# A change to a kernel

A Trainium2 kernel in raw Bass. Each change is traced through the code before it is run; then its result is given, and at the end why.

## The inputs

From the reference program:

~~~python
D_MODEL = 1024
BATCH = 1
SEQ = 512
DEPTH = 1
DEC_BATCH = 1
DEC_SEQ = 256
PAST_LEN = 128
D_MIX = D_MODEL
ATTN_WIDTH = D_MIX // 2
POOL_WIDTH = D_MIX - ATTN_WIDTH
V_HEAD_DIM = 128
MLA_HEADS = ATTN_WIDTH // V_HEAD_DIM
QK_NOPE_DIM = 128
QK_ROPE_DIM = 64
QK_DIM = QK_NOPE_DIM + QK_ROPE_DIM
Q_LORA_RANK = 384
KV_LORA_RANK = 256
ROPE_THETA = 10000.0
Q_BLOCK = 128
POOL_WINDOWS = (2, 4, 8, 16)
N_POOL_GROUPS = len(POOL_WINDOWS)
POOL_CH = POOL_WIDTH // N_POOL_GROUPS
IN_WIDTH = Q_LORA_RANK + KV_LORA_RANK + QK_ROPE_DIM + POOL_WIDTH
N_GROUPS = 4
EXPERTS_PER_GROUP = 8
N_EXPERTS = N_GROUPS * EXPERTS_PER_GROUP
TOP_K = 2
EXPERT_HIDDEN = 256
EPS = 1e-6
kernel_name = "hymba_mla_pool_hmoe_encoder"
_drawn_inputs = setup_inputs
def setup_inputs(seed: int = 0) -> dict:
    key = jax.random.key(seed)
    ks = jax.random.split(key, 22)
    f32 = jnp.float32
    def nrm(k, shape, fan_in):
        return jax.random.normal(k, shape, f32) * (fan_in ** -0.5)
    def gain(k, shape):
        return 1.0 + 0.1 * jax.random.normal(k, shape, f32)
    return {
        "x_prompt": jax.random.normal(ks[0], (BATCH, SEQ, D_MODEL), f32),
        "x_sample": jax.random.normal(ks[1], (DEC_BATCH, DEC_SEQ, D_MODEL), f32),
        "g_attn_norm": gain(ks[2], (DEPTH, D_MODEL)),
        "w_in": nrm(ks[3], (DEPTH, D_MODEL, IN_WIDTH), D_MODEL),
        "g_q_lat": gain(ks[4], (DEPTH, Q_LORA_RANK)),
        "g_kv_lat": gain(ks[5], (DEPTH, KV_LORA_RANK)),
        "w_uq": nrm(ks[6], (DEPTH, Q_LORA_RANK, MLA_HEADS * QK_DIM), Q_LORA_RANK),
        "w_ukv": nrm(ks[7], (DEPTH, KV_LORA_RANK, MLA_HEADS * (QK_NOPE_DIM + V_HEAD_DIM)), KV_LORA_RANK),
        "g_q_head": gain(ks[8], (DEPTH, QK_DIM)),
        "g_k_head": gain(ks[9], (DEPTH, QK_DIM)),
        "w_pool": nrm(ks[10], (DEPTH, N_POOL_GROUPS, POOL_CH, POOL_CH), POOL_CH),
        "pool_scale": gain(ks[11], (DEPTH, POOL_WIDTH)),
        "w_out": nrm(ks[12], (DEPTH, D_MIX, D_MODEL), D_MIX),
        "g_ffn_norm": gain(ks[13], (DEPTH, D_MODEL)),
        "w_group_router": nrm(ks[14], (DEPTH, D_MODEL, N_GROUPS), D_MODEL),
        "b_group_router": 0.01 * jax.random.normal(ks[15], (DEPTH, N_GROUPS), f32),
        "w_expert_router": nrm(ks[16], (DEPTH, D_MODEL, N_EXPERTS), D_MODEL),
        "b_expert_router": 0.01 * jax.random.normal(ks[17], (DEPTH, N_EXPERTS), f32),
        "w_gate": nrm(ks[18], (DEPTH, N_EXPERTS, D_MODEL, EXPERT_HIDDEN), D_MODEL),
        "w_up": nrm(ks[19], (DEPTH, N_EXPERTS, D_MODEL, EXPERT_HIDDEN), D_MODEL),
        "w_down": nrm(ks[20], (DEPTH, N_EXPERTS, EXPERT_HIDDEN, D_MODEL), EXPERT_HIDDEN),
    }
def setup_inputs(seed=0):
    import zlib
    import numpy as np
    out = dict(_drawn_inputs(seed))
    spreads = {}
    factors = {'g_q_lat': 3.152,
     'g_q_head': 3.731,
     'g_k_head': 3.481,
     'b_group_router': 46.914,
     'b_expert_router': 4.928}
    for name, (base, spread) in spreads.items():
        noise = np.random.default_rng([zlib.crc32(name.encode()), seed]).standard_normal(out[name].shape)
        drawn = base * np.exp(spread * noise) if base else spread * noise
        out[name] = __import__('jax').numpy.asarray(drawn.astype(out[name].dtype))
    for name, factor in factors.items():
        out[name] = (out[name] * factor).astype(out[name].dtype)
    return out
~~~

## The kernel

This version passes the check below. Parts that the changes do not touch are left out, as marked.

~~~python
from contextlib import ExitStack
import numpy as np
import concourse.bass as bass
from concourse import mybir
from concourse.alu_op_type import AluOpType as ALU
F32 = mybir.dt.float32
F32R = mybir.dt.float32r
BF16 = mybir.dt.bfloat16
I32 = mybir.dt.int32
U32 = mybir.dt.uint32
ACT = mybir.ActivationFunctionType
AX = mybir.AxisListType
P = 128
D = 1024
KD = D // P
SEQS = (512, 256)
T = sum(SEQS)
NT = T // P
FIRST = (0, SEQS[0] // P)
TILES = tuple(s // P for s in SEQS)
H = 4
DN, DR, DV = 128, 64, 128
DQK = DN + DR
RQ, RKV = 384, 256
KQ, KKV = RQ // P, RKV // P
NU = 512
NG, GC = 4, 128
# ... lines 28 to 31 left out
EG, EPG = 4, 8
E = EG * EPG
FH = 256
LANE = 64
PAIRS = E // 2
PASSES = T // LANE
# ... lines 38 to 40 left out
SCALE = float(DQK) ** -0.5
BIG = 1e30
C_ID, C_LTRI, C_IOTA = 0, P, 2 * P
# ... lines 44 to 46 left out
def host_constants():
# ... lines 48 to 56 left out
    rope = np.concatenate([cos, sin, cos, sin], -1).astype(np.float32)
# ... lines 58 to 68 left out
        for kind in range(3):
# ... lines 70 to 73 left out
    tokens = (np.arange(P)[:, None] + P * np.arange(NT)[None, :]).astype(np.int32)
    slots = np.broadcast_to((T + np.arange(2 * LANE))[None, :, None], (PASSES, 2 * LANE, PAIRS))
    slots = np.ascontiguousarray(slots.reshape(-1, 1).astype(np.int32))
    zeros = np.zeros((P, D), np.float32)
# ... lines 78 to 84 stand in the diff
        def sem(name):
            return ctx.enter_context(nc.semaphore(name))
        def region(size, *groups):
            got = []
            for group in groups:
                with ExitStack() as one:
                    used = 0
                    for name, shape, dt in group:
                        got.append(one.enter_context(nc.sbuf_tensor(name, shape, dt)))
                        used += (int(np.prod(shape[1:])) * (2 if dt == BF16 else 4) + 31) // 32 * 32
                    assert used <= size, (group[0][0], used, size)
            hold = group[0][0] + "_region"
# ... lines 97 to 110 stand in the diff
            W_BYTES,
            [("expert_w1", [P, 2, 3, 2 * D], F32)],
# ... lines 113 to 115 left out
        (qT, kT, w_in_hi, o_hi, pool_hi, w_out_hi, pool_lo0, w2, xT, s_act, hid, hT) = region(
            2 * H * T * 4 + KD * IN_W * 4,
            [("qT", [P, H, T], F32), ("kT", [P, H, T], F32), ("w_in_hi", [P, KD, IN_W], F32R)],
            [("o_hi", [P, H, T], F32R), ("pool_hi", [P, NG, T], F32R), ("w_out_hi", [P, KD, D], F32R),
# ... lines 120 to 134 stand in the diff
            [("w_uq_hi", [P, KQ, H * DQK], F32R), ("w_ukv_sb", [P, KKV, H * (DN + DV)], F32),
             ("x_sb", [P, 2, D], F32), ("aT_hi", [P, KD, P], F32R),
# ... lines 137 to 154 left out
        V_ATTN, V_Q, V_KV, V_NOPE, V_POOL = 0, KD, KD + KQ, KD + KQ + KKV, KD + KQ + KKV + 2
        ps = ctx.enter_context(nc.psum_tensor("ps", [P, 8, 512], F32))
        ident = consts[:, C_ID:C_ID + P]
# ... lines 158 to 162 left out
        gains_in, setup_dram = sem("gains_in"), sem("setup_dram")
# ... lines 164 to 167 left out
        x_res_in, g_ffn_in = sem("x_res_in"), sem("g_ffn_in")
# ... lines 169 to 185 left out
        s_ready, row_max, neg_max, exp_done, recip_done, p_done, p_tr = (
            sem(n) for n in ("s_ready", "row_max", "neg_max", "exp_done", "recip_done", "p_done", "p_tr"))
# ... lines 188 to 194 stand in the diff
        wts_done, val_done, slot_a_done, slot_b_done, slot_mm = (
# ... lines 196 to 202 stand in the diff
                self.o = o
                self.gathered = [sem(f"{prefix}gathered{b}") for b in range(3 if o == 0 else 1)]
                self.x_tr, self.x_act, self.x_dve = sem(prefix + "x_tr"), sem(prefix + "x_act"), sem(prefix + "x_dve")
                self.gu_mm, self.silu_done = sem(prefix + "gu_mm"), sem(prefix + "silu_done")
                self.gate_done, self.hid_done = sem(prefix + "gate_done"), sem(prefix + "hid_done")
                self.h_tr, self.hT_done, self.y_mm = sem(prefix + "h_tr"), sem(prefix + "hT_done"), sem(prefix + "y_mm")
                self.y_act, self.y_dve, self.added = sem(prefix + "y_act"), sem(prefix + "y_dve"), sem(prefix + "added")
        main, over = PassSignals("main_", 0), PassSignals("more_", 1)
# ... lines 211 to 222 left out
        def load_pair(sp, j, b, parts=range(6)):
            for n in parts:
                what, lane = n // 2, n % 2
                if n >= 3:
                    sp.wait_ge(part_in[n - 3], 16 * (j + 1))
                elif not (isinstance(j, int) and j == 0):
                    sp.wait_ge(part_in[n + 3], 16 * j)
                name, k = ("w_gate", "w_up", "w_down")[what], 2 if what == 2 else KD
                src = a[name][0, bass.ds(PAIRS * lane + j, 1)].rearrange("e (p k) f -> p (e k f)", k=k)
                sp.dma_start(weights[b][:, lane, what, :], src).then_inc(part_in[n], 16)
# ... lines 233 to 261 left out
        def pT_copy(eng, m, u):
# ... lines 263 to 267 left out
            dst = pT[:, u, 0:TILES[s], qt * P:(qt + 1) * P]
            src = ps[:, 4 + u, 0:SEQS[s]].rearrange("p (c t) -> p c t", c=TILES[s])
# ... lines 270 to 276 left out
        def o_copy(eng, m, u):
            eng.wait_ge(pv_done, 2 * last_of_head.index(m) + u + 1)
            place, n, h = o_place(m)
            if u == 0:
                eng.activation(o_hi[:, h, place], ps[:, 6, 0:n], ACT.Copy).then_inc(o_act, 1)
            else:
                eng.tensor_copy(o_hi[:, h + 1, place], ps[:, 7, 0:n]).then_inc(o_dve, 1)
        def o_split(dve, m):
            g = last_of_head.index(m)
            place, n, h = o_place(m)
            for u, high_done in ((1, o_dve), (0, o_act)):
# ... lines 288 to 294 stand in the diff
            def load_x(i):
# ... lines 296 to 299 left out
                sp.dma_start(w_in_raw[:, k, :], a["w_in"][0, k * P:(k + 1) * P, :]).then_inc(w_row_in[k], 16)
# ... lines 301 to 313 stand in the diff
                small += [(g_rope[:, 2 * n, :], g.partition_broadcast(P)),
                          (g_rope[:, 2 * n + 1, 0:half], g[:, half:DR].partition_broadcast(P)),
                          (g_rope[:, 2 * n + 1, half:DR], g[:, 0:half].partition_broadcast(P))]
            with nc.allow_non_contiguous_dma(reason="a few hundred short rows"):
# ... lines 318 to 326 stand in the diff
                load_x(i)
# ... lines 328 to 337 left out
            for k in range(KD):
                if k >= 3:
                    sp.wait_ge(w_out_lo_done, k - 2)
# ... lines 341 to 379 stand in the diff
            sp.reg_mov(more, 0)
            def refill(j, b):
                todo = sp.value_load(counts_i[0:1, 3, bass.ds(j - 3, 1)], min_val=0, max_val=PASSES - 1)
                sp.reg_add(more, more, todo)
                passes = sp.snap(more)
                def used(kind):
                    sp.wait_ge(kind(main), j - 2)
                    sp.wait_ge(kind(over), passes)
# ... lines 388 to 397 left out
        def _(pe):
            def x_transposes(i):
# ... lines 400 to 403 left out
                for k in range(KD):
                    mm = pe.transpose(ps[:, k // 4, (k % 4) * P:(k % 4 + 1) * P], x_sb[:, i % 2, k * P:(k + 1) * P], ident)
                    if k % 4 == 3:
                        mm.then_inc(x_tr, 1)
            def split_product(dst, ks, l_hi, l_lo, r_hi, r_lo, first=True, last=True, lo_ready=None):
# ... lines 409 to 413 left out
                for k in ks:
                    mm = pe.matmul(dst, l_lo(k), r_hi(k), start=False, stop=(last and k == ks[-1]))
# ... lines 416 to 605 left out
            def out_part(i, n, pool_part):
# ... lines 607 to 616 left out
                mm = split_product(dst, range(H, KD), lambda k: pool_hi[:, k - H, t],
# ... lines 618 to 620 left out
            def h_transposes(i, half):
# ... lines 622 to 624 left out
                for k in range(4):
                    c = half * 512 + k * P
                    mm = pe.transpose(ps[:, 4, k * P:(k + 1) * P], h_sb[:, i % 2, c:c + P], ident)
                mm.then_inc(a2_tr, 1)
            def logits(i, half):
# ... lines 630 to 635 left out
                for k in range(4 * half, 4 * half + 4):
                    mm = pe.matmul(ps[:, 7, 0:EG + E], a2T[:, k, :], w_router[:, k, :], start=(k == 0), stop=(k == KD - 1))
                if half == 1:
                    mm.then_inc(lg_mm, 1)
            def ranks(i):
                pe.wait_ge(mask_done, i + 1)
                if i >= 1:
                    pe.wait_ge(pos_done, i)
                pe.matmul(ps[:, 6, 0:E], ones_bf, m_sum[:, 0, :], start=True, stop=False)
# ... lines 645 to 653 stand in the diff
                out_part(i, 0, False)
# ... lines 655 to 672 left out
            slots(NT - 1)
            pe.wait_ge(pos_done, NT)
            pe.matmul(ps[:, 6, 128:128 + E], ones_bf, m_sum[:, 0, :], start=True, stop=True).then_inc(total_mm, 1)
            pe.wait_ge(counts_done, 1)
# ... lines 677 to 684 stand in the diff
                pe.wait_ge(q.x_dve, n + 1)
                for g in range(2):
                    if q is main:
                        for lane in range(2):
                            pe.wait_ge(part_in[2 * g + lane], 16 * (n + 1))
                    for k in range(KD):
                        for lane in range(2):
                            r = slice(lane * LANE, (lane + 1) * LANE)
                            mm = pe.matmul(ps[r, 2, g * FH:(g + 1) * FH], xT[:, q.o, k, r], w_gu(b, lane, k, g),
                                           start=(k == 0), stop=(k == KD - 1))
                mm.then_inc(q.gu_mm, 1)
            def hidden_transposes(q, n):
                pe.wait_ge(q.hid_done, n + 1)
                for k in range(2):
                    mm = pe.transpose(ps[:, 3, k * P:(k + 1) * P], hid[:, q.o, k, :], ident)
                mm.then_inc(q.h_tr, 1)
            def down(q, b, n):
                pe.wait_ge(q.hT_done, n + 1)
                for half in range(2):
                    for k in range(2):
                        for lane in range(2):
                            r = slice(lane * LANE, (lane + 1) * LANE)
                            mm = pe.matmul(ps[r, 4 + half, :], hT[:, q.o, k, r], w_dn(b, lane, k, half),
# ... lines 708 to 733 left out
        def _(act):
# ... lines 735 to 767 left out
            for i in range(NT):
                S = stats[:, i, :]
# ... lines 770 to 814 left out
            for m, (s, hp, qt) in enumerate(units):
                n = SEQS[s]
                for u in range(2):
# ... lines 818 to 821 left out
                    act.activation(p_sb[:, w % 4, 0:n], ps[:, 2 * (m % 2) + u, 0:n], ACT.Exp, bias=a_stat[:, w % 4, 1:2],
                                   scale=SCALE, accum_out=a_stat[:, w % 4, 2:3]).then_inc(exp_done, 1)
# ... lines 824 to 848 left out
            def square_h(i, half):
                act.wait_ge(h_done, 2 * i + half + 1)
                if i >= 1:
                    act.wait_ge(h_rstd, i)
                act.activation(h_junk[:, half * 512:(half + 1) * 512], h_sb[:, i % 2, half * 512:(half + 1) * 512], ACT.Square,
                               scale=1.0 / 32.0, accum_out=route_f[:, 400 + half:401 + half]).then_inc(h_sq, 1)
            def hT_out(i, half):
                act.wait_ge(a2_tr, 2 * i + half + 1)
                if i >= 1:
# ... lines 858 to 877 stand in the diff
                    route_exps(i - 1)
                hT_out(i, 0)
# ... lines 880 to 918 stand in the diff
            run_pairs(act, pair)
        @block.vector
        def _(dve):
            steps = {"rope": 0, "route": 0}
            def link(kind, signal, ins):
                steps[kind] += 1
                ins.then_inc(signal, 1)
                dve.wait_ge(signal, steps[kind])
# ... lines 927 to 957 left out
                link("rope", rope_step, dve.tensor_tensor(t[:, 1, :, half:DR], x[:, :, 0:half], hi, ALU.mult))
# ... lines 959 to 969 left out
            for i in range(NT):
                S = stats[:, i, :]
                pt = i - FIRST[0 if i < FIRST[1] else 1]
                cT_copy(i)
                if i == 0:
# ... lines 975 to 979 left out
                    dve.wait_ge(gains_in, 16 * N_GAINS)
                    for n in range(4):
# ... lines 982 to 987 stand in the diff
                    aT_low(i + 1)
                if i >= 1:
                    dve.wait_ge(r_tr, i)
                    dve.tensor_copy(rT[:, :, (i - 1) * P:i * P], ps[:, 7, :].rearrange("p (n t) -> p n t", n=4)).then_inc(rT_done, 1)
                dve.wait_ge(q_sq, i + 1)
                dve.tensor_reduce(S[:, 12:16], junk[:, 0:H * DQK].rearrange("t (h w) -> t h w", h=H), AX.X, ALU.add).then_inc(q_ss, 1)
# ... lines 994 to 1060 left out
                                             scalar=gains[:, V_POOL + g:V_POOL + g + 1], in1=pool_hi[:, g, place].bitcast(F32),
                                             op0=ALU.mult, op1=ALU.subtract).then_inc(mix_done, 1)
            RF = route_f
            dve.wait_ge(d_mm, NG)
            dve.memset(RF[:, 128:136], -3e38).then_inc(bf_set, 1)
            dve.wait_ge(g_ffn_in, 48)
            def residual(i, n):
                if n == 0:
# ... lines 1069 to 1087 stand in the diff
                dve.wait_ge(lg_mm, i + 1)
                dve.wait_ge(h_rstd, i + 1)
# ... lines 1090 to 1107 left out
                step(dve.max(RF[:, 144:152], RF[:, 192:192 + E]))
                dve.tensor_tensor(RF[:, 178:179], RF[:, 145:146], RF[:, 144:145], ALU.subtract).then_inc(exp_in, 1)
                step(dve.max_index(route_u[:, 8:16], RF[:, 144:152], RF[:, 192:192 + E]))
                step(dve.tensor_copy(RF[:, 182:184], route_u[:, 8:10]))
# ... lines 1112 to 1118 stand in the diff
                dve.tensor_scalar(RF[:, 188:189], RF[:, 182:183], float(PAIRS), float(LANE), ALU.is_ge, ALU.mult)
                step(dve.tensor_scalar(RF[:, 189:190], RF[:, 182:183], float(PAIRS), float(LANE * PAIRS - PAIRS), ALU.is_ge, ALU.mult))
            def route_weights(i):
# ... lines 1122 to 1134 stand in the diff
                dve.wait_ge(mask_done, i + 1)
                rank = ps[:, 6, 0:E]
                for c in range(2):
                    ins = dve.tensor_tensor_reduce(out=RF[:, 320 + E * c:320 + E * (c + 1)], in0=RF[:, 224 + E * c:224 + E * (c + 1)],
# ... lines 1139 to 1150 left out
            def table_place(i):
# ... lines 1152 to 1160 left out
                dve.tensor_tensor(m_sum[:, 0, :], m_sum[:, 0, :], m_sum[:, 1, :], ALU.add).then_inc(pos_done, 1)
            for i in range(NT):
# ... lines 1163 to 1166 left out
                residual(i, 1)
                if i >= 1:
# ... lines 1169 to 1176 stand in the diff
            table_place(NT - 1)
            dve.wait_ge(slot_mm, NT)
            for lane in range(2):
                r = slice(lane * LANE, (lane + 1) * LANE)
                dve.tensor_scalar(idx_all[r, 0:PAIRS], ps[r, 5, PAIRS * lane:PAIRS * (lane + 1)], spare_row[r], None,
                                  ALU.add).then_inc(idx_done, 1)
# ... lines 1183 to 1189 stand in the diff
            c = RF[0:1, 224:224 + E]
            link("route", route_step, dve.tensor_copy(c, ps[0:1, 6, 128:128 + E]))
# ... lines 1192 to 1195 left out
            dve.tensor_scalar(counts_i[0:1, 3, :], counts_i[0:1, 0, :], 6, None, ALU.arith_shift_right).then_inc(counts_done, 1)
            dve.wait_ge(counts_done, 1)
            dve.wait_ge(idx_done, 5)
# ... lines 1199 to 1216 stand in the diff
                dve.wait_ge(q.h_tr, n + 1)
                dve.tensor_copy(hT[:, q.o, :, :], ps[:, 3, 0:FH].rearrange("p (k t) -> p k t", k=2)).then_inc(q.hT_done, 1)
            def y_copy(q, n, buf):
                dve.wait_ge(q.y_mm, n + 1)
                y_free(dve, q, n)
                dve.tensor_copy(y_sb[:, buf, 512:1024], ps[:, 5, :]).then_inc(q.y_dve, 1)
# ... lines 1223 to 1243 left out
        def _(pool):
            steps = [0]
            def step(ins):
# ... lines 1247 to 1252 stand in the diff
            def x_part(i):
                S = stats[:, i, :]
# ... lines 1255 to 1259 left out
            for i in range(NT):
                S = stats[:, i, :]
# ... lines 1262 to 1280 left out
            for k in range(KD):
                pool.wait_ge(w_out_hi_done, k + 1)
# ... lines 1283 to 1288 stand in the diff
                    pool.indirect_dma_start(
                        out=slot_table, out_offset=bass.IndirectOffsetOnAxis(ap=idx_pos[:, i, c:c + 1], axis=0),
                        in_=tok_ids[:, i:i + 1], in_offset=None).then_inc(slots_stored, 16)
            def h_part(i):
                pool.wait_ge(h_sq, 2 * (i + 1))
                step(pool.tensor_scalar(route_f[:, 402:403], route_f[:, 400:401], EPS, route_f[:, 401:402], ALU.add, ALU.add))
                pool.tensor_tensor(route_f[:, 404 + i:405 + i], route_f[:, 402:403], neg_half[:, 0:1], ALU.pow).then_inc(h_rstd, 1)
            for i in range(NT):
# ... lines 1297 to 1312 stand in the diff
            def more_gathers():
                gather(more_rows[:, :], table, idx_now[:, 6:7], over.gathered[0])
                gather(more_gate[:, :], gate_table, idx_now[:, 6:7], over.gathered[0])
# ... lines 1316 to 1319 left out
            def set_idx(col, j):
                pool.tensor_copy(idx_now[:, col:col + 1], idx_all[:, bass.ds(j, 1)]).then_inc(idx_set, 1)
            def gather_pair(j, b, count):
                set_idx(b, j)
                ready((idx_set, count))
# ... lines 1325 to 1331 stand in the diff
                    pool.dma_start(idx_now[:, 6:7], src[bass.ds(p, 1), :, bass.ds(j, 1)].rearrange("a s c -> (a s) c")).then_inc(over_idx_in, 16)
# ... lines 1333 to 1336 left out
            def first_more_gather(j):
                todo = pool.value_load(counts_i[0:1, 3, bass.ds(j, 1)], min_val=0, max_val=PASSES - 1)
                with pool.If(todo > 0):
                    pool.tensor_copy(idx_now[:, 6:7], idx_more[:, bass.ds(j, 1)]).then_inc(more_set, 1)
# ... lines 1341 to 1351 left out
            def pair(j, i, b, last):
# ... lines 1353 to 1372 left out
                if not last:
                    first_more_gather(j + 1)
            def add_count(j):
# ... lines 1376 to 1381 stand in the diff
            pool.wait_ge(counts_done, 1)
            pool.wait_ge(gates_stored, 16 * NT)
# ... lines 1384 to 1386 left out
            pool.wait_ge(main.added, 16 * PAIRS)
            pool.wait_ge(main.gathered[PAIRS % 3], 16 * (PAIRS // 3 + 1))
# ... lines 1389 to 1407 left out
~~~

## The check

Each version is built for the chip and then run in the instruction-level simulator with its race detector on. The run must end, and the outputs must be finite and agree with the reference within bounds. A version can fail by a data race, a semaphore race, a deadlock, NaN or inf, wrong values, a read of memory that it has not written, or a refusal by the build. The simulator fills memory that was never written with NaN and refuses most reads of bytes that still belong to an earlier tile.

## Change 1, to the kernel above

~~~diff
--- before.py
+++ after.py
@@ -78,7 +78,7 @@
     return {"consts": c, "rope": rope, "band": band.reshape(P, -1), "tokens": tokens, "slots": slots, "zeros": zeros}
 def build(nc, a, out):
     table = nc.dram_tensor("token_rows", [T, D], F32, kind="Internal").ap()
-    gate_table = nc.dram_tensor("token_gates", [T, E], F32, kind="Internal").ap()
+    gate_table = nc.dram_tensor("token_gates", [T, E + 1], F32, kind="Internal").ap()
     slot_table = nc.dram_tensor("slot_tokens", [PASSES * BLOCK, 1], I32, kind="Internal").ap()
     ctx = ExitStack()
     with ctx:
@@ -97,14 +97,15 @@
             ctx.enter_context(nc.sbuf_tensor(hold, [P, size // 4], F32))
             return got
         (consts, bf_consts, gains, tok_ids, neg_half, idx_pos, counts_i, m_sum, w_router, g_router,
-         idx_all, idx_more, idx_now, gate_all, gate, gate_rows) = region(
-            4448,
+         idx_all, idx_more, idx_now, gate_all, gate, gate_rows, g_x) = region(
+            4608,
             [("consts_sb", [P, C_W], F32), ("bf_consts", [P, 2, P], BF16), ("gains", [P, N_VEC], F32),
              ("tok_ids", [P, NT], I32), ("neg_half", [P, 8], F32),
              ("idx_pos", [P, NT, 2], I32), ("counts_i", [1, 4, PAIRS], I32), ("m_sum", [P, 2, E], BF16),
              ("w_router", [P, KD, EG + E], F32), ("g_router", [P, KD], F32),
              ("idx_all", [P, PAIRS + 1], I32), ("idx_more", [P, PAIRS], I32), ("idx_now", [P, 7], I32),
-             ("gate_all", [P, PAIRS], F32), ("gate", [P, 4], F32), ("gate_rows", [P, 2, E], F32)])
+             ("gate_all", [P, PAIRS, 2], F32), ("gate", [P, 4, 2], F32), ("gate_rows", [P, 2, E + 1], F32),
+             ("g_x", [P, KD], F32)])
         ATT_FLOATS = 12 * 512 + 2 * T + NG * 3 * BANDW + NG * GC + 16
         W_BYTES = 2 * (2 * KD * FH + 2 * D) * 4
         (w1, w_in_raw, w_uq_raw, w_in_lo, w_uq_lo, q_x, w_out_lo, o_lo, w_out_raw0) = region(
@@ -120,15 +121,15 @@
              ("pool_lo0", [P, 2, T], F32R)],
             [("expert_w2", [P, 2, 3, 2 * D], F32), ("xT", [P, 2, KD, P], F32), ("s_act", [P, 2, FH], F32),
              ("hid", [P, 2, 2, P], F32), ("hT", [P, 2, 2, P], F32)])
-        (rT, v_sb, u_sb, x_res, h_sb, rows, a2T, g_ffn, route_f, route_u, route_i, h_junk, r_bias, slot_a, slot_b,
+        (rT, v_sb, u_sb, x_res, h_sb, a2T, route_f, route_u, route_i, h_junk, r_bias, slot_a, slot_b,
          g_rows, more_rows, more_gate, y_sb) = region(
             3 * H * T * 4,
             [("rT", [P, 4, T], F32), ("v_sb", [P, NT, H * DV], F32), ("u_sb", [P, NT, NU], F32)],
-            [("x_res", [P, D], F32), ("h_sb", [P, 2, D], F32), ("rows", [P, 2, D], F32),
-             ("a2T", [P, KD, P], F32), ("g_ffn", [P, D], F32), ("route_f", [P, 420], F32),
+            [("x_res", [P, D], F32), ("h_sb", [P, 2, D], F32),
+             ("a2T", [P, KD, P], F32), ("route_f", [P, 420], F32),
              ("route_u", [P, 24], U32), ("route_i", [P, 2, 2], I32), ("h_junk", [P, D], F32), ("r_bias", [P, EG + E], F32),
-             ("slot_a", [P, 2, P], F32), ("slot_b", [P, 2, 2 * E], F32)],
-            [("g_rows", [P, 3, D], F32), ("more_rows", [P, D], F32), ("more_gate", [P, E], F32), ("y_sb", [P, 4, D], F32)])
+             ("slot_a", [P, 2, P], F32), ("slot_b", [P, 2, 3, E], F32)],
+            [("g_rows", [P, 3, D], F32), ("more_rows", [P, D], F32), ("more_gate", [P, E + 1], F32), ("y_sb", [P, 4, D], F32)])
         (w_uq_hi, w_ukv, x_sb, aT_hi, aT_lo, cn, cT_hi, cT_lo, cT_kv, junk, q_n, q_r, k_n, k_raw, k_r, rope_t, rope_k,
          rope_tab, stats, p_sb, pT, dT, band, w_pool, a_stat, w_out_raw1, w_out_raw2, _, pool_lo2, w0) = region(
             57472,
@@ -188,7 +189,7 @@
         pT_act, pT_dve = sem("pT_act"), sem("pT_dve")
         pv_done, o_act, o_dve, o_lo_done = sem("pv_done"), sem("o_act"), sem("o_dve"), sem("o_lo_done")
         d_mm, dT_done, mix_mm, mix_done = sem("d_mm"), sem("dT_done"), sem("mix_mm"), sem("mix_done")
-        o_mm, h_done, h_sq, h_rstd, a2_done = (sem(n) for n in ("o_mm", "h_done", "h_sq", "h_rstd", "a2_done"))
+        o_mm, h_done, h_sq, h_rstd = (sem(n) for n in ("o_mm", "h_done", "h_sq", "h_rstd"))
         a2_tr, a2T_done, lg_mm, lg_bias = (sem(n) for n in ("a2_tr", "a2T_done", "lg_mm", "lg_bias"))
         route_step, route_exp, exp_in = (sem(n) for n in ("route_step", "route_exp", "exp_in"))
         mask_done, rank_mm, pos_done, gates_done = (sem(n) for n in ("mask_done", "rank_mm", "pos_done", "gates_done"))
@@ -196,7 +197,7 @@
             sem(n) for n in ("wts_done", "val_done", "slot_a_done", "slot_b_done", "slot_mm"))
         h_stored, rows_stored, gates_stored, slots_stored = (
             sem(n) for n in ("h_stored", "rows_stored", "gates_stored", "slots_stored"))
-        total_mm, counts_done, last_scaled = sem("total_mm"), sem("counts_done"), sem("last_scaled")
+        total_mm, counts_done, router_in = sem("total_mm"), sem("counts_done"), sem("router_in")
         idx_done, idx_rest_in, idx_set = sem("idx_done"), sem("idx_rest_in"), sem("idx_set")
         class PassSignals:
             def __init__(self, prefix, o):
@@ -288,7 +289,8 @@
                 dve.wait_ge(high_done, g + 1)
                 dve.tensor_tensor(o_lo[:, h + u, place], ps[:, 6 + u, 0:n], o_hi[:, h + u, place].bitcast(F32),
                                   ALU.subtract).then_inc(o_lo_done, 1)
-        N_GAINS = 11
+        N_GAINS = 7
+        N_ROUTER = 5
         block = ctx.enter_context(nc.Block())
         @block.sync
         def _(sp):
@@ -301,13 +303,7 @@
             load_x(1)
             sp.dma_start(w_uq_raw[:, :, :], a["w_uq"][0].rearrange("(k p) n -> p k n", k=KQ)).then_inc(w_uq_in, 16)
             sp.dma_start(w_ukv[:, :, :], a["w_ukv"][0].rearrange("(k p) n -> p k n", k=KKV)).then_inc(w_ukv_in, 16)
-            small = [
-                (rope_tab[:, :, :, :].rearrange("p n t r -> p (n t r)"), a["rope"]),
-                (tok_ids[:, :], a["tokens"]),
-                (w_router[:, :, 0:EG], a["w_group_router"][0].rearrange("(k p) n -> p k n", k=KD)),
-                (w_router[:, :, EG:], a["w_expert_router"][0].rearrange("(k p) n -> p k n", k=KD)),
-                (g_router[:, :], a["g_ffn_norm"][0].rearrange("(k p) -> p k", k=KD)),
-            ]
+            small = [(rope_tab[:, :, :, :].rearrange("p n t r -> p (n t r)"), a["rope"])]
             half = DR // 2
             for n, name in enumerate(("g_q_head", "g_k_head")):
                 g = a[name][0:1, DN:DQK]
@@ -318,9 +314,6 @@
                 for dst, src in small:
                     sp.dma_start(dst, src).then_inc(gains_in, 16)
             assert len(small) == N_GAINS
-            sp.dma_start(slot_table.rearrange("(a b) c -> a (b c)", a=P),
-                         a["slots"].rearrange("(a b) c -> a (b c)", a=P)).then_inc(setup_dram, 16)
-            sp.dma_start(out[T:T + P, :], a["zeros"]).then_inc(setup_dram, 16)
             for i in range(2, NT):
                 sp.wait_ge(x_sq, i - 1)
                 sp.wait_ge(x_tr, 2 * (i - 1))
@@ -341,39 +334,18 @@
                 sp.dma_start(w_out_raw[k % 3][:, :], a["w_out"][0, k * P:(k + 1) * P, :]).then_inc(w_row_in[k], 16)
             sp.wait_ge(d_mm, NG)
             sp.dma_start(x_res[:, :], x_dram(0)).then_inc(x_res_in, 16)
-            sp.dma_start(g_ffn[:, :], a["g_ffn_norm"].partition_broadcast(P)).then_inc(g_ffn_in, 16)
             sp.dma_start(r_bias[:, 0:EG], a["b_group_router"].partition_broadcast(P)).then_inc(g_ffn_in, 16)
             sp.dma_start(r_bias[:, EG:], a["b_expert_router"].partition_broadcast(P)).then_inc(g_ffn_in, 16)
             sp.wait_ge(mix_mm, NG)
             sp.wait_ge(dT_done, 2 * NG)
             sp.wait_ge(w_out_lo_done, KD)
             load_pair(sp, 0, 0)
-            def store_rows(i):
-                sp.wait_ge(a2_done, i + 1)
-                if i >= 1:
-                    sp.wait_ge(rows_stored, 16 * i)
-                sp.dma_start(table[i * P:(i + 1) * P, :], rows[:, i % 2, :]).then_inc(rows_stored, 16)
-            def store_gates(i):
-                sp.wait_ge(gates_done, i + 1)
-                if i >= 1:
-                    sp.wait_ge(gates_stored, 16 * i)
-                sp.dma_start(gate_table[i * P:(i + 1) * P, :], gate_rows[:, i % 2, :]).then_inc(gates_stored, 16)
             for i in range(NT):
                 sp.wait_ge(h_done, 2 * (i + 1))
                 sp.dma_start(out[i * P:(i + 1) * P, :], h_sb[:, i % 2, :]).then_inc(h_stored, 16)
                 if i + 1 < NT:
                     sp.dma_start(x_res[:, :], x_dram(i + 1)).then_inc(x_res_in, 16)
-                else:
-                    load_pair(sp, 1, 1, range(2))
-                if i >= 1:
-                    store_rows(i - 1)
-                if i >= 2:
-                    store_gates(i - 2)
-            store_rows(NT - 1)
-            store_gates(NT - 2)
-            load_pair(sp, 1, 1, range(2, 4))
-            store_gates(NT - 1)
-            load_pair(sp, 1, 1, range(4, 6))
+            load_pair(sp, 1, 1)
             load_pair(sp, 2, 2)
             sp.wait_ge(counts_done, 1)
             more = sp.alloc_register("more_total")
@@ -645,9 +617,9 @@
                 pe.matmul(ps[:, 6, 0:E], ltri_bf, m_sum[:, 1, :], start=False, stop=True).then_inc(rank_mm, 1)
             def slots(i):
                 pe.wait_ge(slot_a_done, i + 1)
-                pe.wait_ge(slot_b_done, 2 * (i + 1))
+                pe.wait_ge(slot_b_done, 3 * (i + 1))
                 for c in range(2):
-                    mm = pe.matmul(ps[:, 5, 0:2 * E], slot_a[:, c, :], slot_b[:, c, :], start=(i == 0 and c == 0),
+                    mm = pe.matmul(ps[:, 5, 0:3 * E], slot_a[:, c, :], slot_b[:, c, :, :].rearrange("t n e -> t (n e)"), start=(i == 0 and c == 0),
                                    stop=(i == NT - 1 and c == 1))
                 mm.then_inc(slot_mm, 1)
             for i in range(NT):
@@ -677,8 +649,9 @@
             def gather_transposes(q, src, landed, uses):
                 pe.wait_ge(landed, 16 * uses)
                 banks = 0 if q is main else 6
+                blocks = src.rearrange("t (p k) -> t k p", k=KD)
                 for k in range(KD):
-                    mm = pe.transpose(ps[:, banks + k // 4, (k % 4) * P:(k % 4 + 1) * P], src[:, k * P:(k + 1) * P], ident)
+                    mm = pe.transpose(ps[:, banks + k // 4, (k % 4) * P:(k % 4 + 1) * P], blocks[:, k, :], ident)
                 mm.then_inc(q.x_tr, 1)
             def gate_up(q, b, n):
                 pe.wait_ge(q.x_act, n + 1)
@@ -858,20 +831,30 @@
                     act.wait_ge(lg_mm, i)
                 act.activation(a2T[:, 4 * half:4 * half + 4, :], ps[:, 4, :].rearrange("p (k t) -> p k t", k=4),
                                ACT.Copy).then_inc(a2T_done, 1)
+            def store_row(i):
+                if i >= 1:
+                    act.wait_ge(rows_stored, 16 * i)
+                act.dma_start(table[i * P:(i + 1) * P, :], h_sb[:, i % 2, :]).then_inc(rows_stored, 16)
+            def store_gates(i):
+                act.wait_ge(gates_done, i + 1)
+                if i >= 1:
+                    act.wait_ge(gates_stored, 16 * i)
+                act.dma_start(gate_table[i * P:(i + 1) * P, :], gate_rows[:, i % 2, :]).then_inc(gates_stored, 16)
+            def slot_part(i, n, col):
+                for c in range(2):
+                    ins = act.activation(slot_b[:, c, n, :], route_f[:, 224 + E * c:224 + E * (c + 1)], ACT.Copy,
+                                         scale=route_f[:, col(c):col(c) + 1])
+                ins.then_inc(slot_b_done, 1)
             def slot_gates(i):
+                act.wait_ge(mask_done, i + 1)
+                if i >= 1:
+                    act.wait_ge(slot_mm, i)
+                slot_part(i, 2, lambda c: 404 + i)
                 act.wait_ge(wts_done, i + 1)
-                if i >= 1:
-                    act.wait_ge(slot_mm, i)
-                for c in range(2):
-                    ins = act.activation(slot_b[:, c, E:2 * E], route_f[:, 224 + E * c:224 + E * (c + 1)], ACT.Copy,
-                                         scale=route_f[:, 185 + c:186 + c])
-                ins.then_inc(slot_b_done, 1)
+                slot_part(i, 1, lambda c: 410 + c)
             def slot_values(i):
                 act.wait_ge(val_done, i + 1)
-                for c in range(2):
-                    ins = act.activation(slot_b[:, c, 0:E], route_f[:, 224 + E * c:224 + E * (c + 1)], ACT.Copy,
-                                         scale=route_f[:, 396 + c:397 + c])
-                ins.then_inc(slot_b_done, 1)
+                slot_part(i, 0, lambda c: 396 + c)
             for i in range(NT):
                 square_h(i, 0)
                 if i >= 1:
@@ -880,39 +863,40 @@
                 if i >= 1:
                     slot_gates(i - 1)
                 square_h(i, 1)
+                store_row(i)
                 hT_out(i, 1)
                 if i >= 1:
                     slot_values(i - 1)
+                    store_gates(i - 1)
             last = NT - 1
-            act.wait_ge(h_rstd, NT)
-            act.wait_ge(h_sq, 2 * NT)
-            act.activation(h_junk[:, :].rearrange("t (k p) -> t p k", k=KD),
-                           h_sb[:, last % 2, :].rearrange("t (p k) -> t p k", k=KD), ACT.Copy,
-                           scale=route_f[:, 404 + last:405 + last]).then_inc(last_scaled, 1)
             route_exps(last)
             slot_gates(last)
             slot_values(last)
+            store_gates(last)
             act.wait_ge(counts_done, 1)
             def x_copy(q, n):
                 act.wait_ge(q.x_tr, n + 1)
                 bank = 0 if q is main else 6
-                act.activation(xT[:, q.o, 0:4, :], ps[:, bank, :].rearrange("p (k t) -> p k t", k=4), ACT.Copy).then_inc(q.x_act, 1)
-            def silu(q, n):
+                for k in range(4):
+                    ins = act.activation(xT[:, q.o, k, :], ps[:, bank, k * P:(k + 1) * P], ACT.Copy, scale=g_x[:, k:k + 1])
+                ins.then_inc(q.x_act, 1)
+            def silu(q, n, g):
                 act.wait_ge(q.gu_mm, n + 1)
-                act.activation(s_act[:, q.o, :], ps[:, 2, 0:FH], ACT.Silu).then_inc(q.silu_done, 1)
+                act.wait_ge(q.gate_done, (n + 1) if q is main else 3 * (n + 1))
+                act.activation(s_act[:, q.o, :], ps[:, 2, 0:FH], ACT.Silu, scale=gate[:, g, 1:2]).then_inc(q.silu_done, 1)
             def y_copy(q, n, buf):
                 act.wait_ge(q.y_mm, n + 1)
                 y_free(act, q, n)
                 act.activation(y_sb[:, buf, 0:512], ps[:, 4, :], ACT.Copy).then_inc(q.y_act, 1)
             more_passes = passes_counter(act)
             def pair(j, i, b, last):
-                silu(main, j)
+                silu(main, j, b)
                 if not last:
                     x_copy(main, j + 1)
                 y_copy(main, j, b)
                 def again(n, p):
                     x_copy(over, n)
-                    silu(over, n)
+                    silu(over, n, 3)
                     y_copy(over, n, 3)
                 more_passes(j, again)
             x_copy(main, 0)
@@ -982,6 +966,8 @@
                         dve.tensor_tensor(rope_tab[:, n, :, :], rope_tab[:, n, :, :],
                                           g_rope[:, n, :].unsqueeze(1).to_broadcast([P, 4, DR]), ALU.mult).then_inc(tables_set, 1)
                     dve.wait_ge(tables_set, 4)
+                if i == 1:
+                    dve.wait_ge(router_in, 16 * N_ROUTER)
                     dve.tensor_tensor(w_router[:, :, :], w_router[:, :, :],
                                       g_router[:, :].unsqueeze(2).to_broadcast([P, KD, EG + E]), ALU.mult).then_inc(tables_set, 1)
                 if 1 <= i < NT - 1:
@@ -1069,19 +1055,12 @@
                     dve.wait_ge(x_res_in, 16 * (i + 1))
                     if i >= 2:
                         dve.wait_ge(h_stored, 16 * (i - 1))
-                        dve.wait_ge(a2_done, i - 1)
+                        dve.wait_ge(rows_stored, 16 * (i - 1))
                         dve.wait_ge(h_sq, 2 * (i - 1))
                         dve.wait_ge(a2_tr, 2 * (i - 1))
                 dve.wait_ge(o_mm, 2 * i + n + 1)
                 dve.tensor_tensor(h_sb[:, i % 2, n * 512:(n + 1) * 512], ps[:, 2 * (i % 2) + n, :], x_res[:, n * 512:(n + 1) * 512],
                                   ALU.add).then_inc(h_done, 1)
-            def second_norm(i):
-                dve.wait_ge(h_rstd, i + 1)
-                if i >= 2:
-                    dve.wait_ge(rows_stored, 16 * (i - 1))
-                dve.scalar_tensor_tensor(out=rows[:, i % 2, 0:D].rearrange("t (k p) -> t p k", k=KD),
-                                         in0=h_sb[:, i % 2, :].rearrange("t (p k) -> t p k", k=KD), scalar=route_f[:, 404 + i:405 + i],
-                                         in1=g_ffn[:, :].rearrange("t (p k) -> t p k", k=KD), op0=ALU.mult, op1=ALU.mult).then_inc(a2_done, 1)
             def step(ins):
                 link("route", route_step, ins)
             def route(i):
@@ -1112,7 +1091,7 @@
                 if i >= 1:
                     dve.wait_ge(rank_mm, i)
                     dve.wait_ge(pos_done, i)
-                    dve.wait_ge(slot_b_done, 2 * i)
+                    dve.wait_ge(slot_b_done, 3 * i)
                 dve.tensor_scalar(RF[:, 224:224 + E], iota, RF[:, 182:183], None, ALU.is_equal)
                 step(dve.tensor_scalar(RF[:, 256:256 + E], iota, RF[:, 183:184], None, ALU.is_equal))
                 dve.tensor_tensor(m_sum[:, 1, :], RF[:, 224:224 + E], RF[:, 256:256 + E], ALU.add).then_inc(mask_done, 1)
@@ -1122,13 +1101,15 @@
                 dve.wait_ge(route_exp, 2 * (i + 1))
                 step(dve.tensor_scalar(RF[:, 184:185], RF[:, 179:180], 1.0, RF[:, 177:178], ALU.add, ALU.mult))
                 step(dve.reciprocal(RF[:, 185:186], RF[:, 184:185]))
-                dve.tensor_tensor(RF[:, 186:187], RF[:, 185:186], RF[:, 179:180], ALU.mult).then_inc(wts_done, 1)
+                step(dve.tensor_tensor(RF[:, 410:411], RF[:, 185:186], RF[:, 404 + i:405 + i], ALU.mult))
+                dve.tensor_tensor(RF[:, 411:412], RF[:, 410:411], RF[:, 179:180], ALU.mult).then_inc(wts_done, 1)
             def gate_row(i):
                 dve.wait_ge(wts_done, i + 1)
                 if i >= 2:
                     dve.wait_ge(gates_stored, 16 * (i - 1))
-                step(dve.tensor_scalar(RF[:, 288:288 + E], RF[:, 256:256 + E], RF[:, 186:187], None, ALU.mult))
-                dve.scalar_tensor_tensor(out=gate_rows[:, i % 2, :], in0=RF[:, 224:224 + E], scalar=RF[:, 185:186],
+                dve.tensor_copy(gate_rows[:, i % 2, E:], RF[:, 404 + i:405 + i])
+                step(dve.tensor_scalar(RF[:, 288:288 + E], RF[:, 256:256 + E], RF[:, 411:412], None, ALU.mult))
+                dve.scalar_tensor_tensor(out=gate_rows[:, i % 2, 0:E], in0=RF[:, 224:224 + E], scalar=RF[:, 410:411],
                                          in1=RF[:, 288:288 + E], op0=ALU.mult, op1=ALU.add).then_inc(gates_done, 1)
             def slot_of(i):
                 dve.wait_ge(rank_mm, i + 1)
@@ -1169,8 +1150,6 @@
                     slot_of(i - 1)
                     table_place(i - 1)
                     gate_row(i - 1)
-                if i + 1 < NT:
-                    second_norm(i)
             route(NT - 1)
             route_weights(NT - 1)
             slot_of(NT - 1)
@@ -1183,7 +1162,8 @@
             dve.tensor_copy(idx_all[:, PAIRS:], spare_row).then_inc(idx_done, 1)
             for lane in range(2):
                 r = slice(lane * LANE, (lane + 1) * LANE)
-                dve.tensor_copy(gate_all[r, :], ps[r, 5, E + PAIRS * lane:E + PAIRS * (lane + 1)]).then_inc(idx_done, 1)
+                dve.tensor_copy(gate_all[r, :, :].rearrange("t j n -> t n j"),
+                                ps[r, 5, E:3 * E].rearrange("t (n e) -> t n e", n=2)[:, :, PAIRS * lane:PAIRS * (lane + 1)]).then_inc(idx_done, 1)
             gate_row(NT - 1)
             dve.wait_ge(total_mm, 1)
             dve.wait_ge(gates_done, NT)
@@ -1199,18 +1179,20 @@
             def x_copy(q, n):
                 dve.wait_ge(q.x_tr, n + 1)
                 bank = 1 if q is main else 7
-                dve.tensor_copy(xT[:, q.o, 4:8, :], ps[:, bank, :].rearrange("p (k t) -> p k t", k=4)).then_inc(q.x_dve, 1)
+                dve.tensor_tensor(xT[:, q.o, 4:8, :], ps[:, bank, :].rearrange("p (k t) -> p k t", k=4),
+                                  g_x[:, 4:8].unsqueeze(2).to_broadcast([P, 4, P]), ALU.mult).then_inc(q.x_dve, 1)
             def gates(j, g):
-                dve.tensor_copy(gate[:, g:g + 1], gate_all[:, bass.ds(j, 1)]).then_inc(main.gate_done, 1)
+                dve.tensor_copy(gate[:, g:g + 1, :], gate_all[:, bass.ds(j, 1), :]).then_inc(main.gate_done, 1)
             def more_gates(j):
                 for lane in range(2):
                     r = slice(lane * LANE, (lane + 1) * LANE)
-                    dve.tensor_copy(gate[r, 3:4], more_gate[r, bass.ds(j + PAIRS * lane, 1)]).then_inc(over.gate_done, 1)
+                    dve.tensor_copy(gate[r, 3, 0:1], more_gate[r, bass.ds(j + PAIRS * lane, 1)]).then_inc(over.gate_done, 1)
+                dve.tensor_copy(gate[:, 3, 1:2], more_gate[:, E:]).then_inc(over.gate_done, 1)
             def hidden(q, n, g):
                 dve.wait_ge(q.silu_done, n + 1)
-                dve.wait_ge(q.gate_done, (n + 1) if q is main else 2 * (n + 1))
+                dve.wait_ge(q.gate_done, (n + 1) if q is main else 3 * (n + 1))
                 dve.scalar_tensor_tensor(out=hid[:, q.o, :, :].rearrange("t k p -> t p k"),
-                                         in0=s_act[:, q.o, :].rearrange("t (p k) -> t p k", k=2), scalar=gate[:, g:g + 1],
+                                         in0=s_act[:, q.o, :].rearrange("t (p k) -> t p k", k=2), scalar=gate[:, g, 0:1],
                                          in1=ps[:, 2, FH:2 * FH].rearrange("t (p k) -> t p k", k=2),
                                          op0=ALU.mult, op1=ALU.mult).then_inc(q.hid_done, 1)
             def hT_copy(q, n):
@@ -1247,6 +1229,16 @@
                 steps[0] += 1
                 ins.then_inc(stat_step, 1)
                 pool.wait_ge(stat_step, steps[0])
+            with nc.allow_non_contiguous_dma(reason="short rows"):
+                for dst, src in ((tok_ids[:, :], a["tokens"]),
+                                 (w_router[:, :, 0:EG], a["w_group_router"][0].rearrange("(k p) n -> p k n", k=KD)),
+                                 (w_router[:, :, EG:], a["w_expert_router"][0].rearrange("(k p) n -> p k n", k=KD)),
+                                 (g_router[:, :], a["g_ffn_norm"][0].rearrange("(k p) -> p k", k=KD)),
+                                 (g_x[:, :], a["g_ffn_norm"][0].rearrange("(p k) -> p k", k=KD))):
+                    pool.dma_start(dst, src).then_inc(router_in, 16)
+            pool.dma_start(slot_table.rearrange("(a b) c -> a (b c)", a=P),
+                           a["slots"].rearrange("(a b) c -> a (b c)", a=P)).then_inc(setup_dram, 16)
+            pool.dma_start(out[T:T + P, :], a["zeros"]).then_inc(setup_dram, 16)
             step(pool.memset(neg_half[:, :], -0.5))
             def power(dst, src, n):
                 return pool.tensor_tensor(dst, src, neg_half[:, 0:n], ALU.pow)
@@ -1283,6 +1275,7 @@
                 pool.tensor_tensor(w_out_lo[:, k, :], w_out_raw[k % 3][:, :], w_out_hi[:, k, :].bitcast(F32),
                                    ALU.subtract).then_inc(w_out_lo_done, 1)
             pool.wait_ge(setup_dram, 32)
+            pool.wait_ge(router_in, 16 * N_ROUTER)
             def fill_slots(i):
                 pool.wait_ge(pos_done, i + 1)
                 for c in range(2):
@@ -1297,16 +1290,9 @@
                 h_part(i)
                 if i >= 2:
                     fill_slots(i - 2)
-            last = NT - 1
-            pool.wait_ge(last_scaled, 1)
-            pool.wait_ge(rows_stored, 16 * (last - 1))
-            pool.tensor_tensor(rows[:, last % 2, :].rearrange("t (k p) -> t k p", k=KD),
-                               h_junk[:, :].rearrange("t (k p) -> t k p", k=KD),
-                               g_ffn[:, :].rearrange("t (p k) -> t k p", k=KD), ALU.mult).then_inc(a2_done, 1)
             fill_slots(NT - 2)
             pool.wait_ge(idx_done, 3)
             pool.wait_ge(rows_stored, 16 * NT)
-            pool.wait_ge(h_stored, 16 * NT)
             def gather(dst, src, idx, done):
                 pool.indirect_dma_start(out=dst, out_offset=None, in_=src, in_offset=bass.IndirectOffsetOnAxis(ap=idx, axis=0),
                                         bounds_check=T - 1, oob_is_err=False).then_inc(done, 16)
@@ -1325,7 +1311,8 @@
                 gather(g_rows[:, b, :], table, idx_now[:, b:b + 1], main.gathered[b])
             def add_rows(q, n, buf, idx):
                 pool.indirect_dma_start(out=out, out_offset=bass.IndirectOffsetOnAxis(ap=idx, axis=0),
-                                        in_=y_sb[:, buf, :], in_offset=None, compute_op=ALU.add).then_inc(q.added, 16)
+                                        in_=y_sb[:, buf, :], in_offset=None, compute_op=ALU.add,
+                                        bounds_check=T - 1, oob_is_err=False).then_inc(q.added, 16)
             def more_gather(j, p):
                 src = slot_table.rearrange("(a s j) c -> a s (j c)", s=2 * LANE, j=PAIRS)
                 with nc.allow_non_contiguous_dma(reason="128 indices"):
@@ -1376,6 +1363,7 @@
                 return 2 * PAIRS - 1 if isinstance(j, int) and j == PAIRS - 1 else 2 * j + 2
             gather(g_rows[:, 0, :], table, idx_all[:, 0:1], main.gathered[0])
             gather(g_rows[:, 1, :], table, idx_all[:, 1:2], main.gathered[1])
+            pool.wait_ge(h_stored, 16 * NT)
             fill_slots(NT - 1)
             pool.wait_ge(slots_stored, 2 * NT * 16)
             pool.dma_start(idx_more[:, :], slot_table[BLOCK:2 * BLOCK, :].rearrange("(s j) c -> s (j c)", j=PAIRS)).then_inc(idx_rest_in, 16)
~~~

### Trace

1. Hunks in order.
- `gate_table` widens to E+1 = 33 columns.
- The constants region goes from 4448 to 4608. `gate_all`, `gate` and `gate_rows` widen, and `g_x` is new.
- The shared region loses `rows` and `g_ffn`, `slot_b` becomes [P,2,3,E], and `more_gate` is 33 wide.
- Semaphores `a2_done` and `last_scaled` go; `router_in` comes.
- SP loses five small loads, two setup DMAs and the row and gate stores.
- PE: `slots` covers 96 columns of bank 5; gather transposes read with stride 8.
- ACT gains `store_row`, `store_gates` and three `slot_part` calls per tile. `x_copy` scales by `g_x`, and `silu` by `gate[:, g, 1:2]`.
- DVE: the router scaling moves to i == 1, `second_norm` goes, weights move to RF 410/411, and `more_gates` increments three times.
- Pool gains the early DMAs. The last scaling goes, `add_rows` gets a bounds check, and `wait_ge(h_stored, ...)` moves behind two gathers.

2. Algebra. The table now holds raw h. The gain is applied per feature in `x_copy`, and rstd must reach both products. `silu` computes Silu(rstd·g). RF 410 is weight·rstd, which `hidden` multiplies into the up product. So w·Silu(rstd·g)·(rstd·u) is correct. The second weight is RF411 = RF410·RF179, as before with rstd included.

3. Feature order. `src.rearrange("t (p k) -> t k p")` block k puts feature 8p+k at partition p. `g_x` is `"(p k) -> p k"` and the weights use `"e (p k) f -> p (e k f)"`. All three agree. ACT takes k 0..3 with a [P,1] scale; DVE takes `g_x[:, 4:8]` broadcast over tokens. One DVE input is PSUM and one SBUF, which is legal.

4. Slot matmul columns. `slot_part(i,0)` is the index, n=1 the gate, n=2 rstd (column 404+i). `ps[r,5,E:3E]` viewed as (n e) and sliced by lane gives [64,2,16]; the destination is rearranged to the same shape. Empty slots get gate 0 and rstd 0, giving zero hidden rows. Increments are three per tile; PE waits `3 * (i + 1)` and DVE `3 * i`. Does ACT know 404+i is written? `mask_done` comes from DVE after `dve.wait_ge(h_rstd, i + 1)`. That read is ordered.

5. Space. Growth: `gate_all` +64, `gate` 0 after padding, `gate_rows` 256 to 288, `g_x` +32. That is 128 against 160 more allowed. Shared group two: 4096+8192+4096+1696+96+32+4096+160+1024+768 = 24256. Group three: 12288+4096+160+16384 = 32928. Both are under 36864.

6. Overlays. g_rows 0/1/2 lie on `x_res`, `h_sb` half 0, `h_sb` half 1; `more_rows` on `a2T`; `more_gate` on route_f columns 0..32; `y_sb` on the rest of route_f, route_u, route_i, h_junk, r_bias and the slot operands. Does anyone still read route_f when `y_sb` is written? The last printed DVE use is the counts row, before `counts_done`, which ACT awaits; ACT's own slot reads are covered by `slot_b_done`, which PE awaits before `slot_mm`. PE's slot reads end at `slot_mm` NT, awaited by DVE. Those bytes are free.

7. Dropped gather rows leave stale bytes. For g_rows these are x and h, which are finite. For `more_gate` they are the bytes of route_f 0..32, last written in lines left out; it cannot be settled here. Such rows belong to spare slots, whose additions `bounds_check=T - 1` now drops.

8. h_sb reuse. For i >= 2 `residual` waits `rows_stored` 16(i-1). At i=2 that is 16, so row store 0 is done; at i=5 it is 64, so row stores 0..3. ACT's `store_row(i)` follows `square_h(i,1)`, which waited both halves, and waits `rows_stored` 16i first, so only one store is in flight. Counts are unambiguous.

9. Does moving the `h_stored` wait expose a race? Gather 1 overwrites `h_sb[:, 0]`, which out-store 4 reads on the SP queue. `residual(5)` awaited only `h_stored` 64, and `rows_stored` concerns the other store. However SP issues the x_res load for tile 5 right after store 4 on the same queue, and `residual(5)` awaits `x_res_in` 96. The Trainium skill's DMA page says that within one queue of one engine, a later descriptor completing guarantees an earlier one has finished reading. Both transfers span 128 partitions, so k = 16 on each. Store 4's reads are thus done before `residual(5)`, hence before `idx_done` and the gather. Gather 0 hits `x_res`, whose last read is `residual(5)`. Out-store 5 reads half 1, which is g_rows 2, gathered after the wait. The additions into `out` also follow it. On the chip the ordering exists, resting on queue order rather than a direct wait; how the race detector models this remains the residual risk.

10. Moved setup DMAs. Seven DMAs start first on Pool. DVE awaits `router_in` 80 at i == 1 before scaling `w_router`; `tok_ids` is used by `fill_slots` after Pool's own wait; `g_x` readers follow DVE signals. `N_GAINS`: 1 + 2·3 = 7, matching. The fifth `tables_set` increment merely comes later.

11. Deadlock test on ACT. At i=1 the order is square, exps(0), hT(1,0), slot_gates(0), square, store_row(1), hT(1,1), slot_values(0), store_gates(0). `store_gates(0)` needs `gate_row(0)`, which on DVE follows `slot_of(0)` and `table_place(0)`; `slot_values(0)` already needed the first of these. `gate_row(2)` needs gate store 0, issued two trips earlier. At the end `store_gates(5)` awaits `gates_done` 6, and DVE's `gate_row(NT - 1)` needs only gate stores 0..3. No cycle appears in the printed lines.

12. `gate` is now read by ACT too. `silu` waits `gate_done` n+1, or 3(n+1) for overflow; `hidden` waits for that count and also for `silu_done`. DVE overwrites a slot only after its `hidden`, so ACT has read it. Whether the DVE calls use index b for `gates` is in lines left out. A Pool wait on `over.gate_done`, if any, is also unseen; printed Pool additions need y signals, which already follow the gate reads.

13. SP's `load_pair(1,1)` and `(2,2)` now follow `h_done` 12, which implies `o_mm` 12, so w_out and o buffers are finished with. The removed `a2_done` waits go with `rows`, and the h_sb reuse is taken over by `rows_stored`.

14. Weighing: no certain fault was found. The riskiest new access is gather 1 into `h_sb[:, 0]` before `h_stored`, closed by `dve.wait_ge(x_res_in, 16 * (i + 1))` through same-queue read order. A detector that ignores that order would call a data race. The forecast is that the version passes.

Verdict before the run: it passes the check (chance of passing: 69 in 100).

### Result

The version deadlocked.

~~~text
DeadlockException: Deadlock detected!
simulate(): machine quiescent with 51 timeline(s) still parked — deadlock:
  core 0 I-124: parked on SemWait { wait: SyncWait { sync_type: semaphore, id: 192, ant_name: Some("h_done"), wait_mode: sem_ge_imm, wait_value: Some(2), wait_reg: None }, receive_overhead_ns: 0 }
  core 0 I-1547: parked on SemWait { wait: SyncWait { sync_type: semaphore, id: 192, ant_name: Some("h_done"), wait_mode: sem_ge_imm, wait_value: Some(1), wait_reg: None }, receive_overhead_ns: 29 }
~~~

## Trying a fix

The message prints two of its 51 parked waits, both on `h_done`. The value 2 fits SP's `sp.wait_ge(h_done, 2 * (i + 1))` at i = 0, and 1 fits PE's `h_transposes(0, 0)`. So the first `residual` never signalled. Just before it, DVE executes `dve.wait_ge(g_ffn_in, 48)`. That count stood for three DMAs of 16: `g_ffn` and the two halves of `r_bias`. The change deleted the `g_ffn` load and kept the wait, so `g_ffn_in` stops at 32 and DVE stays there. The wait must ask for the two remaining loads. Restoring a third load would bring back a tile that the change removed. The other printed totals agree: `N_GAINS` 7, `N_ROUTER` 5, `setup_dram` 32 and `idx_done` 5.

~~~diff
--- before.py
+++ after.py
@@ -1050,5 +1050,5 @@
             dve.wait_ge(d_mm, NG)
             dve.memset(RF[:, 128:136], -3e38).then_inc(bf_set, 1)
-            dve.wait_ge(g_ffn_in, 48)
+            dve.wait_ge(g_ffn_in, 32)
             def residual(i, n):
                 if n == 0:
~~~

Two `r_bias` loads give exactly 32, so DVE reaches `residual(0, 0)` with both halves landed, and `h_done` starts to count. The patch adds no access and no space. The risk lies in what the early stop hid: gather 1 before the `h_stored` wait, and left-out lines that may still count two `over.gate_done` increments a pass. The printed counts of the later phases balance, so a pass is more likely than not. Chance of passing: 83 in 100.

The patched version passed the check.

The run bears out the cause, and the patch cures the fault: DVE still waits for both bias loads and for nothing more. It gives up no part of the change. No other place to mend shows in the printed lines. The risk named in the forecast, that left-out lines may still count two `over.gate_done` increments a pass, stopped nothing in this run. The patched version was not run on a chip.

## Why change 1 failed

The rule is in the code: a wait for a count that its increments cannot reach never ends, and whatever stands behind it on that engine never starts. In the passing kernel the third DMA supplied the missing 16. A chip would hang too: the Trainium skill's page on debugging hangs names unsatisfiable semaphore waits as a usual cause.

The trace in hindsight. No step visited `dve.wait_ge(g_ffn_in, 48)`. Step 1 records that the region "loses `rows` and `g_ffn`", but its SP line does not name the removed `g_ffn` load or its increment. That line's "five small loads" does not fit the `small` list, which loses four entries (`N_GAINS` goes from 11 to 7). The fifth short load on Pool, `g_x`, is new. Step 10 counts `router_in` and `N_GAINS`, not `g_ffn_in`.

Step 11 says "No cycle appears in the printed lines", but a shortfall needs no cycle, and the step walked only ACT's order and the `gate_row` waits. Step 13 lists the waits that go with removed blocks, not the increments. The printed wait and the surviving loads were enough to foresee the hang.

Step 14 put the main risk at gather 1, and its forecast of a pass was wrong. Step 9 rests on queue order: the cited rule holds within one queue of one DMA engine, for a later descriptor known to be complete. The full `x_res_in` count on sixteen engines fits it, so the argument stands as likely. The patched version leaves that order as it was, and the check accepted it; the chip is not settled by that.

To carry over. When a change deletes a DMA or instruction that carries `then_inc`, add up the increments left on that semaphore and compare the sum with every wait on it, including waits outside the diff.
